# A change to a kernel

A Trainium2 kernel in Tile. Each change is traced through the code before it is run; then its result is given, and at the end why.

## The inputs

From the reference program:

~~~python
D_MODEL = 1024
BATCH = 1
SEQ = 512
DEPTH = 2
MLA_HEADS = 4
MLA_Q_LORA = 384
MLA_KV_LORA = 256
MLA_NOPE_DIM = 128
MLA_ROPE_DIM = 64
MLA_V_DIM = 128
MLA_WIDTH = MLA_HEADS * MLA_V_DIM
ROPE_THETA = 10000.0
Q_BLOCK = 128
MLSTM_HEADS = 4
MLSTM_HEAD_DIM = 64
MLSTM_WIDTH = MLSTM_HEADS * MLSTM_HEAD_DIM
MLSTM_CONV = 5
MLSTM_CHUNK = 64
FNET_GROUPS = 4
FNET_GROUP_DIM = 64
FNET_WIDTH = FNET_GROUPS * FNET_GROUP_DIM
MIX_WIDTH = MLA_WIDTH + MLSTM_WIDTH + FNET_WIDTH
IN_SPLITS = (MLA_Q_LORA, MLA_KV_LORA, MLA_ROPE_DIM, MLSTM_WIDTH, MLSTM_WIDTH, MLSTM_WIDTH, 4 * MLSTM_HEADS, FNET_WIDTH)
D_IN = MLA_Q_LORA + MLA_KV_LORA + MLA_ROPE_DIM + 3 * MLSTM_WIDTH + 4 * MLSTM_HEADS + FNET_WIDTH
D_FF = 2816
PLE_DIM = 256
EPS = 1e-6
kernel_name = 'hybrid_mla_mlstm_fnet_macaron_encoder'
~~~

The reference program's inputs, by name, type and shape:

~~~text
x: float32 [1, 512, 1024]
p: float32 [2, 1, 512, 256]
positions: int32 [1, 512]
ffn1_norm: float32 [2, 1024]
ffn1_w_gate: float32 [2, 1024, 2816]
ffn1_w_up: float32 [2, 1024, 2816]
ffn1_w_down: float32 [2, 2816, 1024]
mix_norm: float32 [2, 1024]
w_in: float32 [2, 1024, 1744]
mla_q_norm: float32 [2, 384]
mla_w_uq: float32 [2, 384, 768]
mla_kv_norm: float32 [2, 256]
mla_w_ukv: float32 [2, 256, 1024]
mlstm_conv_w: float32 [2, 5, 256]
mlstm_conv_b: float32 [2, 256]
mlstm_w_q: float32 [2, 4, 64, 64]
mlstm_w_k: float32 [2, 4, 64, 64]
mlstm_i_bias: float32 [2, 2, 4]
mlstm_f_bias: float32 [2, 2, 4]
mlstm_head_norm: float32 [2, 256]
mlstm_skip: float32 [2, 256]
fnet_w: float32 [2, 4, 64, 64]
fnet_b: float32 [2, 256]
w_out: float32 [2, 1024, 1024]
ffn2_norm: float32 [2, 1024]
ffn2_w_gate: float32 [2, 1024, 2816]
ffn2_w_up: float32 [2, 1024, 2816]
ffn2_w_down: float32 [2, 2816, 1024]
ple_gate_norm: float32 [2, 1024]
ple_w_gate: float32 [2, 1024, 1024]
ple_w_proj: float32 [2, 256, 1024]
ple_post_norm: float32 [2, 1024]
final_norm: float32 [1024]
~~~

## The kernel

This version passes the check below.

~~~python
import math
from contextlib import ExitStack
import numpy as np
import concourse.bass as bass
import concourse.tile as tile
from concourse import mybir
from concourse._compat import with_exitstack
F32 = mybir.dt.float32
F32R = mybir.dt.float32r
I32 = mybir.dt.int32
AF = mybir.ActivationFunctionType
ALU = mybir.AluOpType
AX = mybir.AxisListType
P = 128
L = 2
D = 1024
T = 512
NT = T // P
NK = D // P
DFF = 2816
NF = DFF // P
QL = 384
KVL = 256
NH = 4
PLE = 256
EPS = 1e-6
HALF = T // 2
NB = HALF + 2
CHUNK = 8 * P
MLA_SCALE = (128 + 64) ** -0.5
_G = {}
_off = 0
for _n, _w in (("ffn1", 8), ("mix", 8), ("ffn2", 8), ("pleg", 8), ("post", 8), ("qn", 3), ("kvn", 2),
               ("cw", 10), ("cb", 2), ("hn", 2), ("skip", 2), ("fb", 2), ("ifb", 16)):
    _G[_n] = (_off, _w)
    _off += _w
GW = _off
NG = L * GW + 8
C_ID = 0
C_ID2 = C_ID + P
C_DFT = C_ID2 + 64
C_INV = C_DFT + 2 * P
C_SGN = C_INV + 1
C_N = C_SGN + 1
TWO_PI = 2.0 * math.pi
_c1 = math.floor(TWO_PI * 2 ** 9) / 2 ** 9
_c2 = math.floor((TWO_PI - _c1) * 2 ** 21) / 2 ** 21
_c3 = TWO_PI - _c1 - _c2
CH = {}
_n = 0
def _chunks(name, count):
    global _n
    CH[name] = _n
    _n += count
_chunks("f1gu", 2 * NF)
_chunks("f1d", NF)
_chunks("inN", 3)
_chunks("inT", 10)
_chunks("inF", 2)
_chunks("small", 1)
_chunks("ukvv", 1)
_chunks("uqr", 1)
_chunks("ukq", NH)
_chunks("out", 8)
_chunks("f2gu", 2 * NF)
_chunks("f2d", NF)
_chunks("proj", 2)
_chunks("gate", 8)
NCH = _n
@with_exitstack
def trunk(ctx: ExitStack, tc, xT, pT, pos, W, gains, cst, dftc, out):
    nc = tc.nc
    pools = lambda name, bufs, **kw: ctx.enter_context(tc.tile_pool(name=name, bufs=bufs, **kw))
    cp = pools("cp", 1)
    hp = pools("hp", 1)
    xp = pools("xp", 1)
    wp = pools("wp", 3)
    sp = pools("sp", 2)
    ps = pools("ps", 4, space=bass.MemoryType.PSUM)
    def bank(tag="ps"):
        return ps.tile([P, T], F32, tag=tag, name=tag)
    mm = nc.tensor.matmul
    V, S, G = nc.vector, nc.scalar, nc.gpsimd
    gv = cp.tile([P, NG], F32, name="gv")
    nc.scalar.dma_start(gv, gains)
    cs = cp.tile([P, C_N], F32, name="cs")
    ident = cs[:, C_ID:C_ID + P]
    ones = cp.tile([P, 1], F32, name="ones")
    V.memset(ones, 1.0)
    identr = cp.tile([P, P], F32R, name="identr")
    ident2 = cp.tile([P, 64], F32R, name="ident2")
    mask = cp.tile([P, 2 * P], F32R, name="mask")
    def late_constants():
        S.copy(identr, ident)
        S.copy(ident2, cs[:, C_ID2:C_ID2 + 64])
        m = sp.tile([P, T], F32, tag="sq", name="m", bufs=1)[:, 0:2 * P]
        V.memset(m, 0.0)
        for d in range(2):
            b = m[:, d * P:(d + 1) * P]
            sgn = 1 if d == 0 else -1
            G.affine_select(b, b, pattern=[[sgn, P]], compare_op=ALU.is_ge, fill=-1e30, base=0, channel_multiplier=-sgn)
        S.copy(mask, m)
    def gcol(l, name, i=0):
        o, _ = _G[name]
        c = l * GW + o + i
        return gv[:, c:c + 1]
    def lo_of(lo, x, hi):
        V.tensor_tensor(lo, x, hi.bitcast(F32), op=ALU.subtract)
    def split(hi, lo, x):
        S.copy(hi, x)
        lo_of(lo, x, hi)
    ahead = {}
    def stream(l, c, width=CHUNK):
        if (l, c) in ahead:
            return ahead.pop((l, c))
        raw = wp.tile([P, width], F32, tag="wraw", name="wraw", bufs=3)
        nc.sync.dma_start(raw, W[l, c, :, 0:width])
        hi = wp.tile([P, width], F32R, tag="whi", name="whi")
        lo = wp.tile([P, width], F32R, tag="wlo", name="wlo")
        split(hi, lo, raw)
        return hi, lo
    def mm3(o, wh, wl, xh, xl, first, last):
        mm(o, wh, xh, start=first, stop=False)
        mm(o, wh, xl, start=False, stop=False)
        mm(o, wl, xh, start=False, stop=last)
    def rsqrt(y, v, n):
        s = sp.tile([P, n], I32, tag="rs_i", name="rs_i")
        V.tensor_single_scalar(s, v.bitcast(I32), 1, op=ALU.arith_shift_right)
        g = sp.tile([P, n], I32, tag="rs_g", name="rs_g")
        V.tensor_scalar(g, s, -1.0, 1597463007.0, op0=ALU.mult, op1=ALU.add)
        g = g.bitcast(F32)
        for i in range(3):
            a = sp.tile([P, n], F32, tag="rs_a", name="rs_a")
            V.scalar_tensor_tensor(a, g, -0.5, g, op0=ALU.mult, op1=ALU.mult)
            V.tensor_tensor(a, a, v, op=ALU.mult)
            t = y if i == 2 else sp.tile([P, n], F32, tag="rs_y", name="rs_y")
            V.scalar_tensor_tensor(t, a, 1.5, g, op0=ALU.add, op1=ALU.mult)
            g = t
    class Norm:
        def __init__(self, n):
            self.n, self.acc = n, None
        def add(self, x):
            if self.acc is None:
                self.acc = sp.tile([P, T], F32, tag="sqacc", name="sqacc")
                S.activation(self.acc, x, AF.Square)
            else:
                sq = sp.tile([P, T], F32, tag="sq", name="sq", bufs=1)
                S.activation(sq, x, AF.Square)
                V.tensor_tensor(self.acc, self.acc, sq, op=ALU.add)
        def tok(self):
            pt = bank("pm")
            for c in range(NT):
                mm(pt[:, c:c + 1], self.acc[:, c * P:(c + 1) * P], ones, start=True, stop=True)
            var = sp.tile([P, NT], F32, tag="var", name="var")
            V.tensor_scalar(var, pt[:, 0:NT], 1.0 / self.n, EPS, op0=ALU.mult, op1=ALU.add)
            r = sp.tile([P, NT], F32, tag="rtok", name="rtok", bufs=4)
            rsqrt(r, var, NT)
            return r
        def bc(self, r, scale=1.0):
            pb = bank("pm")
            for c in range(NT):
                mm(pb[:, c * P:(c + 1) * P], r[:, c:c + 1].to_broadcast([P, P]), ident, start=True, stop=True)
            rb = sp.tile([P, T], F32, tag="rbc", name="rbc", bufs=3)
            S.activation(rb, pb, AF.Copy, scale=scale)
            return rb
    cosT = cp.tile([P, T], F32, name="cosT")
    sinT = cp.tile([P, T], F32, name="sinT")
    def rope_tables():
        def tile(tag, dt=F32, bufs=None):
            return sp.tile([P, T], dt, tag=tag, name="rope", bufs=bufs)
        pi = tile("sq", I32, 1)
        nc.scalar.dma_start(pi, pos)
        r = tile("rbc", bufs=3)
        V.tensor_copy(r, pi)
        V.tensor_scalar(r, r, cs[:, C_INV:C_INV + 1], None, op0=ALU.mult)
        k = tile("rbc", bufs=3)
        V.tensor_scalar(k, r, 1.0 / TWO_PI, None, op0=ALU.mult)
        big = 1.5 * 2.0 ** 23
        V.tensor_scalar(k, k, big, None, op0=ALU.add)
        V.tensor_scalar(k, k, -big, None, op0=ALU.add)
        k1 = tile("sqacc")
        big1 = 1.5 * 2.0 ** 34
        V.tensor_scalar(k1, k, big1, None, op0=ALU.add)
        V.tensor_scalar(k1, k1, -big1, None, op0=ALU.add)
        k0 = tile("sqacc")
        V.tensor_tensor(k0, k, k1, op=ALU.subtract)
        for m, cc in ((k1, _c1), (k0, _c1), (k1, _c2), (k0, _c2), (k, _c3)):
            V.scalar_tensor_tensor(r, m, -cc, r, op0=ALU.mult, op1=ALU.add)
        V.tensor_scalar(r, r, math.pi, -math.pi, op0=ALU.min, op1=ALU.max)
        sn = tile("sq", bufs=1)
        S.activation(sn, r, AF.Sin)
        S.activation(r, r, AF.Sin, scale=0.5)
        V.tensor_scalar(sinT, sn, cs[:, C_SGN:C_SGN + 1], None, op0=ALU.mult)
        V.tensor_tensor(r, r, r, op=ALU.mult)
        V.tensor_scalar(cosT, r, -2.0, 1.0, op0=ALU.mult, op1=ALU.add)
    h = hp.tile([P, NK, T], F32, name="h")
    class Stage:
        def __init__(self, g):
            self.g, self.norm = g, Norm(D)
            self.hi, self.lo = [None] * NK, [None] * NK
        def chunk(self, m, norm=True):
            xh = xp.tile([P, T], F32R, tag="xh", name="xh", bufs=NK)
            S.activation(xh, h[:, m], AF.Copy, scale=self.g(m))
            xl = xp.tile([P, T], F32R, tag="xl", name="xl", bufs=NK)
            V.scalar_tensor_tensor(xl, h[:, m], self.g(m), xh.bitcast(F32), op0=ALU.mult, op1=ALU.subtract)
            self.hi[m], self.lo[m] = xh, xl
            if norm:
                self.norm.add(h[:, m])
        def tok(self):
            self.rt = self.norm.tok()
        def bc(self):
            self.rb = self.norm.bc(self.rt)
    def blocks(o, hi, lo, st, base=0):
        for k in range(NK):
            b = slice((base + k) * P, (base + k + 1) * P)
            mm3(o, hi[:, b], lo[:, b], st.hi[k], st.lo[k], k == 0, k == NK - 1)
    def ffn(l, cgu, cd, st, nxt, first=False):
        with tc.tile_pool(name="ap", bufs=2) as ap:
            acts, todo = [], []
            ready = 2 if first else 0
            def gated(pg, pu):
                t = ap.tile([P, T], F32, tag="t", name="t")
                V.tensor_tensor(t, pg, st.rb, op=ALU.mult)
                S.activation(t, t, AF.Silu)
                a = ap.tile([P, T], F32, tag="a", name="a")
                V.tensor_tensor(a, pu, t, op=ALU.mult)
                ah = ap.tile([P, T], F32R, tag="ah", name="ah", bufs=NF)
                al = ap.tile([P, T], F32R, tag="al", name="al", bufs=NF)
                split(ah, al, a)
                acts.append((ah, al))
            for f in range(NF):
                ps2 = []
                for i in range(2):
                    wh, wl = stream(l, cgu + 2 * f + i)
                    ps2.append(bank("pm" if i else "ps"))
                    blocks(ps2[i], wh, wl, st)
                    if 2 * f + i == ready:
                        st.tok()
                    if 2 * f + i == ready + 1:
                        st.bc()
                todo.append(ps2)
                if 2 * f + 1 > ready:
                    for x in todo:
                        gated(*x)
                    todo = []
                if first and f == 3:
                    late_constants()
                    rope_tables()
            cur, at = None, -1
            for m in range(NK):
                py = bank("pm" if m % 2 else "ps")
                for f in range(NF):
                    b = m * NF + f
                    if b // 8 != at:
                        at = b // 8
                        cur = stream(l, cd + at)
                    c = slice((b % 8) * P, (b % 8 + 1) * P)
                    mm3(py, cur[0][:, c], cur[1][:, c], acts[f][0], acts[f][1], f == 0, f == NF - 1)
                y = ap.tile([P, T], F32, tag="t", name="t")
                V.tensor_tensor(y, py, st.rb, op=ALU.mult)
                V.scalar_tensor_tensor(h[:, m], y, 0.5, h[:, m], op0=ALU.mult, op1=ALU.add)
                nxt.chunk(m)
    def mix(l, st, nxt):
        with tc.tile_pool(name="mp", bufs=1) as mp:
            SLOTS = {"t2": 5, "tm": 3, "w1": 6, "sx": 4, "cx": 4, "m": 6, "hs": 2, "lat": 10}
            def t2(name, tag="t2", dt=F32):
                return mp.tile([P, T], dt, tag=tag, name=name, bufs=SLOTS[tag])
            def pair(name, tag):
                return t2(name + "h", tag, F32R), t2(name + "l", tag, F32R)
            def xpair():
                return (xp.tile([P, T], F32R, tag="xh", name="xh", bufs=NK),
                        xp.tile([P, T], F32R, tag="xl", name="xl", bufs=NK))
            def inT(i, tag="ps"):
                wh, wl = stream(l, CH["inT"] + i)
                pt = bank(tag)
                blocks(pt, wh, wl, st)
                return pt
            ys = [None] * NK
            def tokens(first, n, width, after=()):
                per = -(-NK // n)
                pns = [bank() for _ in range(NT)]
                for k in range(NK):
                    if k % per == 0:
                        wh, wl = stream(l, first + k // per, width * min(per, NK - k))
                    b = slice((k % per) * width, (k % per + 1) * width)
                    for c in range(NT):
                        ts = slice(c * P, (c + 1) * P)
                        xh, xl, pn = st.hi[k][:, ts], st.lo[k][:, ts], pns[c][:, 0:width]
                        mm(pn, xh, wh[:, b], start=k == 0, stop=False)
                        mm(pn, xh, wl[:, b], start=False, stop=False)
                        mm(pn, xl, wh[:, b], start=False, stop=k == NK - 1)
                    if k in after:
                        after[k]()
                return pns
            va = mp.tile([P, NT, NH, 65], F32, name="va")
            V.memset(va[:, :, :, 64:65], 1.0)
            g16 = mp.tile([P, NT, 16], F32, name="g16")
            o = l * GW + _G["ifb"][0]
            pns = tokens(CH["inN"], 3, 272, {3: st.tok, 6: st.bc})
            pmx = [inT(j, "pm") for j in range(2)]
            for c in range(NT):
                V.scalar_tensor_tensor(g16[:, c], pns[c][:, 256:272], st.rt[:, c:c + 1], gv[:, o:o + 16],
                                       op0=ALU.mult, op1=ALU.add)
                S.activation(va[:, c, :, 0:64], pns[c][:, 0:256].rearrange("p (h d) -> p h d", d=64), AF.Copy,
                             scale=st.rt[:, c:c + 1])
            plat = [inT(4), inT(5)]
            f8 = g16[:, :, 8:16]
            na = mp.tile([P, NT, 8], F32, name="na")
            V.scalar_tensor_tensor(na, f8, -1.0, f8, op0=ALU.mult, op1=ALU.min)
            S.activation(na, na, AF.Exp)
            S.activation(na, na, AF.Ln, bias=1.0)
            gp = mp.tile([P, NT, 2, 2, 32], F32, name="gp")
            V.memset(gp, 0.0)
            V.tensor_copy(gp[:, :, 0, :, 0:4], g16[:, :, 0:8].rearrange("p c (d h) -> p c d h", d=2))
            for d in range(2):
                V.scalar_tensor_tensor(gp[:, :, 1, d, 0:4], f8[:, :, 4 * d:4 * d + 4], 0.0, na[:, :, 4 * d:4 * d + 4],
                                       op0=ALU.min, op1=ALU.subtract)
            def row(name):
                return t2(name, "w1")[0:64]
            zrow = row("zrow")[:, 0:P]
            V.memset(zrow, 0.0)
            pq = bank("pm")
            for c in range(NT):
                nc.tensor.transpose(pq[:, c * P:(c + 1) * P], gp[:, c].rearrange("p q d h -> p (q d h)"), ident)
            iT, lfT = row("iT"), row("lfT")
            S.copy(iT, pq[0:64])
            S.copy(lfT, pq[64:128])
            mT, bT = row("mT"), row("bT")
            for d in range(2):
                q = slice(32 * d, 32 * d + 32)
                v = slice(None) if d == 0 else slice(None, None, -1)
                V.tensor_tensor_scan(mT[q, v], lfT[q, v], iT[q, v], 0.0, op0=ALU.add, op1=ALU.max)
                for c in range(NT):
                    bc, lc = bT[q, c * P:(c + 1) * P], lfT[q, c * P:(c + 1) * P]
                    V.tensor_tensor_scan(bc[:, v], zrow[q], lc[:, v], 0.0, op0=ALU.add, op1=ALU.add)
            mprev = mp.tile([64, NT], F32, name="mprev")
            V.memset(mprev, 0.0)
            m3 = mT.rearrange("p (c t) -> p c t", t=P)
            b3 = bT.rearrange("p (c t) -> p c t", t=P)
            V.tensor_copy(mprev[0:32, 1:NT], m3[0:32, 0:NT - 1, P - 1])
            V.tensor_copy(mprev[32:64, 0:NT - 1], m3[32:64, 1:NT, 0])
            blm = mp.tile([64, NT], F32, name="blm")
            V.tensor_tensor(blm[0:32], b3[0:32, :, P - 1], m3[0:32, :, P - 1], op=ALU.subtract)
            V.tensor_tensor(blm[32:64], b3[32:64, :, 0], m3[32:64, :, 0], op=ALU.subtract)
            dec = mp.tile([64, NT], F32, name="dec")
            V.tensor_tensor(dec, blm, mprev, op=ALU.add)
            S.activation(dec, dec, AF.Exp)
            qhl = mp.tile([P, T], F32R, name="qhl")
            rhl = mp.tile([P, T], F32R, name="rhl")
            qa, qb = t2("qa"), t2("qb")
            V.tensor_tensor(iT, iT, bT, op=ALU.subtract)
            V.tensor_tensor(bT, bT, mT, op=ALU.subtract)
            for z, d in ((iT, qhl), (bT, rhl)):
                S.copy(d[0:64], z)
                lo_of(d[64:128], z, d[0:64])
            V.tensor_scalar(qb[0:64], mT, -1.0, None, op0=ALU.mult)
            for q, z, w in ((qa, iT, blm), (qb[64:128], bT, mprev)):
                V.tensor_tensor(q[0:64].rearrange("p (c t) -> p c t", t=P), z.rearrange("p (c t) -> p c t", t=P),
                                w.unsqueeze(2).to_broadcast([64, NT, P]), op=ALU.add)
            cols = []
            for n, z in ((1, qa), (2, qb)):
                pq = bank("pm")
                w = 64 * n
                for c in range(NT):
                    nc.tensor.transpose(pq[:, c * w:(c + 1) * w], z[0:w, c * P:(c + 1) * P], ident[0:w, 0:w])
                src = pq[:, 0:NT * w].rearrange("p (c a d h) -> p c a d h", a=n, d=2, h=32)[:, :, :, :, 0:4]
                for a in range(n):
                    dst = mp.tile([P, NT, 2, 4], F32, name="col%d%d" % (n, a))
                    S.activation(dst, src[:, :, a], AF.Exp)
                    cols.append(dst)
            wsN, emN, wstN = cols
            pd = bank("pm")
            for j in range(4):
                for e in range(2):
                    r = 32 * (j // 2) + 2 * (j % 2) + e
                    mm(pd[64 * e:64 * e + 64, 4 * j:4 * j + 4], ident[0:64, r:r + 1].to_broadcast([64, 64]), dec,
                       start=True, stop=True)
            decN = mp.tile([P, 4, NT], F32, name="decN")
            V.tensor_copy(decN, pd[:, 0:16].rearrange("p (j c) -> p j c", c=NT))
            plat += [inT(6), inT(7)]
            xc, xcs, sg = [], [], []
            for j in range(2):
                mx = t2("mx")
                V.tensor_tensor(mx, pmx[j], st.rb, op=ALU.mult)
                acc = t2("cacc")
                V.tensor_scalar(acc, mx, gcol(l, "cw", 2 * 2 + j), None, op0=ALU.mult)
                for i in (0, 1, 3, 4):
                    a, b = max(0, 2 - i), T - max(0, i - 2)
                    V.scalar_tensor_tensor(acc[:, a:b], mx[:, a + i - 2:b + i - 2], gcol(l, "cw", 2 * i + j), acc[:, a:b],
                                           op0=ALU.mult, op1=ALU.add)
                x1 = t2("xc", "sx")
                S.activation(x1, acc, AF.Silu, bias=gcol(l, "cb", j))
                hl = pair("xc", "cx")
                split(hl[0], hl[1], x1)
                V.tensor_scalar(x1, x1, gcol(l, "skip", j), None, op0=ALU.mult)
                xc.append(x1)
                xcs.append(hl)
            swh, swl = stream(l, CH["small"], 768)
            qT, kT, kN = [], [], []
            for j in range(2):
                for i, dst in ((0, qT), (1, kT)):
                    b = slice((2 * i + j) * P, (2 * i + j + 1) * P)
                    pt = bank("pm")
                    mm3(pt, swh[:, b], swl[:, b], xcs[j][0], xcs[j][1], True, True)
                    r = t2("qk", "m")
                    if i == 0:
                        S.activation(r, pt, AF.Copy, scale=0.125)
                    else:
                        S.copy(r, pt)
                    dst.append(r)
                b = slice((2 + j) * P, (3 + j) * P)
                pt = bank("pm")
                for c in range(NT):
                    ts = slice(c * P, (c + 1) * P)
                    mm3(pt[:, ts], xcs[j][0][:, ts], xcs[j][1][:, ts], swh[:, b], swl[:, b], True, True)
                r = t2("kN", "m")
                S.copy(r, pt)
                kN.append(r)
            def latent_in(pts, width):
                nm, fs = Norm(width), []
                for pt in pts:
                    f = t2("lat")
                    V.tensor_tensor(f, pt, st.rb, op=ALU.mult)
                    nm.add(f)
                    fs.append(f)
                return nm, fs
            def latent_out(fs, rb, gname):
                out = []
                for j, f in enumerate(fs):
                    V.scalar_tensor_tensor(f, f, gcol(l, gname, j), rb, op0=ALU.mult, op1=ALU.mult)
                    out.append(pair("lat", "lat"))
                    split(*out[j], f)
                return out
            def rope(src):
                rot = t2("rot")
                for q in range(4):
                    nc.scalar.dma_start(rot[32 * q:32 * q + 32], src[32 * (q ^ 1):32 * (q ^ 1) + 32])
                V.tensor_tensor(src, src, cosT, op=ALU.mult)
                V.tensor_tensor(rot, rot, sinT, op=ALU.mult)
                V.tensor_tensor(src, src, rot, op=ALU.add)
                hl = pair("rope", "w1")
                split(*hl, src)
                return hl
            nk, fk = latent_in(plat[0:2], KVL)
            rk = nk.tok()
            kr = t2("kr")
            V.tensor_tensor(kr, plat[2], st.rb, op=ALU.mult)
            krh, krl = rope(kr)
            ck = latent_out(fk, nk.bc(rk), "kvn")
            Cst = [mp.tile([P, NT, 2, 65], F32, name="cst%d" % j) for j in range(2)]
            for d in range(2):
                order = (0, 1, 2) if d == 0 else (3, 2, 1)
                for j in range(2):
                    kw = t2("kw", "tm").rearrange("p (c h e) -> p c h e", c=NT, h=2)
                    V.tensor_tensor(kw, kN[j].rearrange("p (c h e) -> p c h e", c=NT, h=2),
                                    wsN[:, :, d, 2 * j:2 * j + 2].unsqueeze(3).to_broadcast([P, NT, 2, 64]), op=ALU.mult)
                    pu = bank("pm")
                    for i, c in enumerate(order):
                        for e in range(2):
                            mm(pu[64 * e:64 * e + 64, 65 * i:65 * i + 65], kw[:, c, e], va[:, c, 2 * j + e],
                               start=True, stop=True)
                    step = 1 if d == 0 else -1
                    for i, c in enumerate(order):
                        u = pu[:, 65 * i:65 * i + 65]
                        if i == 0:
                            V.tensor_copy(Cst[j][:, c + step, d], u)
                        else:
                            V.scalar_tensor_tensor(Cst[j][:, c + step, d], Cst[j][:, c, d],
                                                   decN[:, 2 * d + j, c:c + 1], u, op0=ALU.mult, op1=ALU.add)
            hs = [t2("hs", "hs") for _ in range(2)]
            for hd in range(NH):
                j, e = hd // 2, hd % 2
                er = slice(64 * e, 64 * e + 64)
                pS = bank("pm")
                for c in range(NT):
                    ts = slice(c * P, (c + 1) * P)
                    mm(pS[:, ts], kT[j][er, ts], qT[j][er, ts], start=True, stop=True)
                hN = mp.tile([P, 2, NT, 65], F32, tag="hN", name="hN", bufs=2)
                for d in range(2):
                    pr = bank("pm")
                    one = ident2[:, 32 * d + hd:32 * d + hd + 1].to_broadcast([P, P])
                    mm(pr, one, rhl, start=True, stop=False)
                    for c in range(NT):
                        ts = slice(c * P, (c + 1) * P)
                        mm(pr[:, ts], qhl[:, ts], one, start=False, stop=False)
                    mm(pr, identr, mask[:, d * P:(d + 1) * P].unsqueeze(1).to_broadcast([P, NT, P]), start=False, stop=True)
                    E = t2("E", "tm")
                    S.activation(E, pr, AF.Exp)
                    V.tensor_tensor(E, E, pS, op=ALU.mult)
                    po = bank("pm")
                    for c in range(NT):
                        mm(po[:, 65 * c:65 * c + 65], E[:, c * P:(c + 1) * P], va[:, c, hd], start=True, stop=True)
                    cc = (1, 2, 3) if d == 0 else (0, 1, 2)
                    for c in cc:
                        mm(po[:, 260 + 65 * (c - cc[0]):260 + 65 * (c - cc[0]) + 65], qT[j][er, c * P:(c + 1) * P],
                           Cst[j][er, c, d], start=True, stop=True)
                    ti = t2("ti", "tm")[:, 0:195].rearrange("p (c v) -> p c v", v=65)
                    V.tensor_tensor(ti, po[:, 260:455].rearrange("p (c v) -> p c v", v=65),
                                    wstN[:, cc[0]:cc[0] + 3, d, hd].unsqueeze(2).to_broadcast([P, 3, 65]), op=ALU.mult)
                    pi3 = po[:, 0:260].rearrange("p (c v) -> p c v", v=65)
                    V.tensor_tensor(hN[:, d, cc[0]:cc[0] + 3], pi3[:, cc[0]:cc[0] + 3], ti, op=ALU.add)
                    lone = 0 if d == 0 else 3
                    S.copy(hN[:, d, lone], pi3[:, lone])
                den = sp.tile([P, 2, NT], F32, tag="den", name="den")
                V.scalar_tensor_tensor(den, hN[:, :, :, 64], -1.0, hN[:, :, :, 64], op0=ALU.mult, op1=ALU.max)
                V.tensor_tensor(den, den, emN[:, :, :, hd].rearrange("p c d -> p d c"), op=ALU.max)
                V.reciprocal(den, den)
                V.tensor_tensor(hN[:, :, :, 0:64], hN[:, :, :, 0:64], den.unsqueeze(3).to_broadcast([P, 2, NT, 64]),
                                op=ALU.mult)
                V.tensor_tensor(hs[j].rearrange("p (c e d) -> p c e d", c=NT, e=2)[:, :, e], hN[:, 0, :, 0:64],
                                hN[:, 1, :, 0:64], op=ALU.add)
            zs = [pair("z%d" % i, "lat") for i in range(2)]
            wf = [stream(l, CH["inF"] + i) for i in range(2)]
            for c in range(NT):
                pn = bank()
                ts = slice(c * P, (c + 1) * P)
                for k in range(NK):
                    b = slice((k % 4) * 256, (k % 4 + 1) * 256)
                    wh, wl = wf[k // 4]
                    xh, xl = st.hi[k][:, ts], st.lo[k][:, ts]
                    mm(pn[:, 0:256], xh, wh[:, b], start=k == 0, stop=False)
                    mm(pn[:, 0:256], xh, wl[:, b], start=False, stop=False)
                    mm(pn[:, 0:256], xl, wh[:, b], start=False, stop=k == NK - 1)
                zh, zl = (z[:, (c % 2) * 256:(c % 2 + 1) * 256] for z in zs[c // 2])
                S.activation(zh, pn[:, 0:256], AF.Copy, scale=st.rt[:, c:c + 1])
                V.scalar_tensor_tensor(zl, pn[:, 0:256], st.rt[:, c:c + 1], zh.bitcast(F32),
                                       op0=ALU.mult, op1=ALU.subtract)
            dh, dl = [], []
            for i in range(2):
                raw = wp.tile([P, NT * NB], F32, tag="wraw", name="wraw", bufs=3)
                nc.sync.dma_start(raw, dftc[i])
                a = wp.tile([P, NT * NB], F32R, tag="whi", name="whi")
                b = wp.tile([P, NT * NB], F32R, tag="wlo", name="wlo")
                split(a, b, raw)
                dh.append(a)
                dl.append(b)
            fw = mp.tile([P, 2 * P], F32, name="fw")
            nc.sync.dma_start(fw, W[l, CH["small"], :, 512:768])
            pm = bank()
            for j in range(2):
                for i in range(2):
                    b = slice((2 * j + i) * P, (2 * j + i + 1) * P)
                    mm(pm[:, b], cs[:, C_DFT + i * P:C_DFT + (i + 1) * P], fw[:, j * P:(j + 1) * P], start=True, stop=True)
            mh, ml = pair("m", "w1")
            split(mh, ml, pm)
            for j in range(2):
                E2 = []
                for i in range(2):
                    mb = slice((2 * j + i) * P, (2 * j + i + 1) * P)
                    pu = bank()
                    for c in range(NT):
                        b = slice(c * NB, (c + 1) * NB)
                        zb = slice((c % 2) * 256 + j * P, (c % 2) * 256 + (j + 1) * P)
                        zh, zl = zs[c // 2]
                        mm3(pu[:, 0:NB], zh[:, zb], zl[:, zb], dh[i][:, b], dl[i][:, b], c == 0, c == NT - 1)
                    uh, ul = pair("u", "w1")
                    split(uh[:, 0:NB], ul[:, 0:NB], pu[:, 0:NB])
                    pe = bank()
                    mm3(pe[:, 0:NB], mh[:, mb], ml[:, mb], uh[:, 0:NB], ul[:, 0:NB], True, True)
                    E2.append(pe)
                os = t2("os")
                S.copy(os[:, 0:NB], E2[1][:, 0:NB])
                y = t2("yf")
                fb = gcol(l, "fb", j)
                V.scalar_tensor_tensor(y[:, 0:HALF + 1], E2[0][:, 0:HALF + 1], fb, os[:, 0:HALF + 1],
                                       op0=ALU.add, op1=ALU.subtract)
                V.scalar_tensor_tensor(y[:, T - 1:HALF:-1], E2[0][:, 1:HALF], fb, os[:, 1:HALF],
                                       op0=ALU.add, op1=ALU.add)
                ys[6 + j] = pair("y", "cx")
                split(*ys[6 + j], y)
            plat += [inT(8), inT(9)]
            nq, fq = latent_in(plat[3:6], QL)
            po = [inT(2)]
            rq = nq.tok()
            po += [inT(3)]
            for j in range(2):
                s = t2("sg", "sx")
                V.tensor_tensor(s, po[j], st.rb, op=ALU.mult)
                S.activation(s, s, AF.Sigmoid)
                sg.append(s)
            cq = latent_out(fq, nq.bc(rq, MLA_SCALE), "qn")
            for j in range(2):
                h4 = hs[j].rearrange("p (g d) -> p g d", d=64)
                hv = t2("hv", "tm")
                S.activation(hv, hs[j], AF.Square)
                ssq = sp.tile([P, 2 * NT], F32, tag="ssq", name="ssq")
                V.tensor_reduce(ssq, hv.rearrange("p (g d) -> p g d", d=64), axis=AX.X, op=ALU.add)
                V.tensor_scalar(ssq, ssq, 1.0 / 64, EPS, op0=ALU.mult, op1=ALU.add)
                rr = sp.tile([P, 2 * NT], F32, tag="rr", name="rr")
                rsqrt(rr, ssq, 2 * NT)
                V.tensor_tensor(h4, h4, rr.unsqueeze(2).to_broadcast([P, 2 * NT, 64]), op=ALU.mult)
                pt = bank("pm")
                for c in range(NT):
                    nc.tensor.transpose(pt[:, c * P:(c + 1) * P], hs[j][:, c * P:(c + 1) * P], ident)
                y = t2("ym", "tm")
                V.scalar_tensor_tensor(y, pt, gcol(l, "hn", j), xc[j], op0=ALU.mult, op1=ALU.add)
                V.tensor_tensor(y, y, sg[j], op=ALU.mult)
                ys[4 + j] = pair("y", "sx")
                split(*ys[4 + j], y)
            def up(wh, wl, base, src):
                pt = bank()
                for j in range(len(src)):
                    b = slice((base + j) * P, (base + j + 1) * P)
                    mm3(pt, wh[:, b], wl[:, b], src[j][0], src[j][1], j == 0, j == len(src) - 1)
                return pt
            def ups(hd):
                wh, wl = stream(l, CH["ukq"] + hd, 640)
                k, q = xpair(), xpair()
                split(*k, up(wh, wl, 0, ck))
                split(*q, up(wh, wl, 2, cq))
                return k, q
            def rotary():
                wh, wl = stream(l, CH["uqr"], 768)
                for i in range(2):
                    f = t2("f")
                    S.copy(f, up(wh, wl, 3 * i, cq))
                    yield rope(f)
            def values():
                wh, wl = stream(l, CH["ukvv"])
                for c in range(NT):
                    pt = bank()
                    ts = slice(c * P, (c + 1) * P)
                    for j in range(2):
                        b = slice(j * T, (j + 1) * T)
                        mm3(pt, ck[j][0][:, ts], ck[j][1][:, ts], wh[:, b], wl[:, b], j == 0, j == 1)
                    v = xpair()
                    split(*v, pt)
                    yield v
            def scores(hd, k, q):
                (kh, kl), (qh, ql) = k, q
                er = slice(64 * (hd % 2), 64 * (hd % 2) + 64)
                Ps = []
                for c in range(NT):
                    ts = slice(c * P, (c + 1) * P)
                    pS = bank("pm")
                    mm3(pS, qh[:, ts], ql[:, ts], kh, kl, True, False)
                    q2, l2 = (z[er, ts] for z in qr[hd // 2])
                    mm(pS, q2, krh[er], start=False, stop=False)
                    mm(pS, q2, krl[er], start=False, stop=False)
                    mm(pS, l2, krh[er], start=False, stop=True)
                    mx = sp.tile([P, 1], F32, tag="mxs", name="mxs", bufs=4)
                    V.tensor_reduce(mx, pS, axis=AX.X, op=ALU.max, negate=True)
                    pr = t2("prob", "m")
                    sm = sp.tile([P, 1], F32, tag="sms", name="sms", bufs=4)
                    S.activation(pr, pS, AF.Exp, bias=mx, accum_out=sm)
                    V.reciprocal(sm, sm)
                    dg = mp.tile([P, P], F32, tag="dg", name="dg", bufs=NT)
                    V.tensor_scalar(dg, ident, sm, None, op0=ALU.mult)
                    Ps.append((pr, dg))
                return Ps
            def weighted(hd, Ps):
                py = bank()
                for kt in range(NT):
                    pt = bank()
                    for c in range(NT):
                        pr, dg = Ps[c]
                        mm(pt[:, c * P:(c + 1) * P], pr[:, kt * P:(kt + 1) * P], dg, start=True, stop=True)
                    ph, pl = pair("p", "t2")
                    split(ph, pl, pt)
                    b = slice(hd * P, (hd + 1) * P)
                    mm3(py, vs[kt][0][:, b], vs[kt][1][:, b], ph, pl, kt == 0, kt == NT - 1)
                ys[hd] = pair("y", "lat")
                split(*ys[hd], py)
            kq = ups(0)
            qr = list(rotary())
            vs = list(values())
            prev = scores(0, *kq)
            for hd in range(1, NH):
                cur = scores(hd, *ups(hd))
                weighted(hd - 1, prev)
                prev = cur
            weighted(NH - 1, prev)
            for m in range(NK):
                wh, wl = stream(l, CH["out"] + m)
                po = bank("pm" if m % 2 else "ps")
                ks = (6, 7, 4, 5, 0, 1, 2, 3)
                for i, k in enumerate(ks):
                    b = slice(k * P, (k + 1) * P)
                    mm3(po, wh[:, b], wl[:, b], ys[k][0], ys[k][1], i == 0, i == NK - 1)
                V.tensor_tensor(h[:, m], h[:, m], po, op=ALU.add)
                nxt.chunk(m)
    def ple(l, st, nxt):
        with tc.tile_pool(name="pp", bufs=2) as pp:
            raw = wp.tile([P, 2 * T], F32, tag="wraw", name="wraw", bufs=3)
            nc.sync.dma_start(raw, pT[l])
            ph = wp.tile([P, 2 * T], F32R, tag="whi", name="whi")
            pl = wp.tile([P, 2 * T], F32R, tag="wlo", name="wlo")
            split(ph, pl, raw)
            nm = Norm(D)
            es = []
            wj = None
            for m in range(NK):
                if m % 4 == 0:
                    wj = stream(l, CH["proj"] + m // 4)
                pe = bank("pm" if m % 2 else "ps")
                for j in range(2):
                    b = slice((2 * (m % 4) + j) * P, (2 * (m % 4) + j + 1) * P)
                    mm3(pe, wj[0][:, b], wj[1][:, b], ph[:, j * T:(j + 1) * T], pl[:, j * T:(j + 1) * T], j == 0, j == 1)
                if m == 3:
                    st.tok()
                if m == 6:
                    st.bc()
                e = pp.tile([P, T], F32, tag="e", name="e", bufs=NK)
                S.copy(e, pe)
                nm.add(e)
                es.append(e)
            pgs = []
            for m in range(NK):
                gh, gl = stream(l, CH["gate"] + m)
                pgs.append(bank("pm" if m % 2 else "ps"))
                blocks(pgs[m], gh, gl, st)
                if m == 0:
                    r = nm.tok()
                if m == 1:
                    rb = nm.bc(r)
                for i in ((), (0, 1), (m,))[min(m, 2)]:
                    V.scalar_tensor_tensor(es[i], es[i], gcol(l, "post", i), rb, op0=ALU.mult, op1=ALU.mult)
                    t = pp.tile([P, T], F32, tag="t", name="t")
                    V.tensor_tensor(t, pgs[i], st.rb, op=ALU.mult)
                    S.activation(t, t, AF.Sigmoid)
                    V.tensor_tensor(t, t, es[i], op=ALU.mult)
                    V.tensor_tensor(h[:, i], h[:, i], t, op=ALU.add)
                    nxt(i)
    def stage(l, name):
        return Stage(lambda m: gcol(l, name, m))
    st = stage(0, "ffn1")
    for m in range(NK):
        nc.scalar.dma_start(h[:, m], xT[:, m])
        st.chunk(m, norm=False)
        if m in (0, 2, 4):
            c = CH["f1gu"] + m // 2
            ahead[0, c] = stream(0, c)
    nc.scalar.dma_start(cs, cst)
    for m in range(NK):
        st.norm.add(h[:, m])
    for l in range(L):
        s_mix, s_f2, s_pl = stage(l, "mix"), stage(l, "ffn2"), stage(l, "pleg")
        ffn(l, CH["f1gu"], CH["f1d"], st, s_mix, l == 0)
        mix(l, s_mix, s_f2)
        ffn(l, CH["f2gu"], CH["f2d"], s_f2, s_pl)
        if l + 1 < L:
            st = stage(l + 1, "ffn1")
            ple(l, s_pl, st.chunk)
        else:
            nm = Norm(D)
            ple(l, s_pl, lambda m: nm.add(h[:, m]))
            rb = nm.bc(nm.tok())
            for m in range(NK):
                V.scalar_tensor_tensor(h[:, m], h[:, m], gv[:, L * GW + m:L * GW + m + 1], rb, op0=ALU.mult, op1=ALU.mult)
                (nc.sync if m % 2 else nc.scalar).dma_start(out[:, m], h[:, m])
def _lhs(w):
    k, m = w.shape
    return w.reshape(k // P, P, m // P, P).transpose(2, 1, 0, 3).reshape(m // P, P, k)
def _rhs(w):
    k, n = w.shape
    return w.reshape(k // P, P, n).transpose(1, 0, 2).reshape(P, -1)
def _cols(v):
    return v.reshape(-1, P).T
def _pack(a):
    W = np.zeros((L, NCH, P, CHUNK), np.float32)
    gains = np.zeros((P, NG), np.float32)
    for l in range(L):
        def put(name, i, blk):
            W[l, CH[name] + i, :, :blk.shape[1]] = blk
        for n in ("1", "2"):
            g, u = _lhs(a[f"ffn{n}_w_gate"][l]), _lhs(a[f"ffn{n}_w_up"][l])
            for f in range(NF):
                put(f"f{n}gu", 2 * f, g[f])
                put(f"f{n}gu", 2 * f + 1, u[f])
            d = _lhs(a[f"ffn{n}_w_down"][l]).reshape(NK, P, NF, P).transpose(1, 0, 2, 3).reshape(P, NF, CHUNK)
            for f in range(NF):
                put(f"f{n}d", f, d[:, f])
        w = a["w_in"][l]
        o = np.cumsum([0, QL, KVL, 64, 256, 256, 256, 16, 256])
        cq, ckv, kr, mx, mv, mo, mif, fin = (w[:, o[i]:o[i + 1]] for i in range(8))
        r = _rhs(np.concatenate([mv, mif], 1))
        put("inN", 0, r[:, 0:816])
        put("inN", 1, r[:, 816:1632])
        put("inN", 2, r[:, 1632:])
        tiles = _lhs(np.concatenate([mx, mo, ckv, kr, kr, cq], 1))
        for i in range(10):
            put("inT", i, tiles[i])
        r = _rhs(fin)
        put("inF", 0, r[:, :CHUNK])
        put("inF", 1, r[:, CHUNK:])
        w = a["mla_w_uq"][l].reshape(QL, NH, 192)
        w = np.concatenate([w[:, :, 128:].reshape(QL, 256), w[:, :, :128].reshape(QL, 512)], 1)
        t = _lhs(w)
        put("uqr", 0, np.concatenate([t[0], t[1]], 1))
        w = a["mla_w_ukv"][l].reshape(KVL, NH, 256)
        tk = _lhs(w[:, :, :128].reshape(KVL, 512))
        for hd in range(NH):
            put("ukq", hd, np.concatenate([tk[hd], t[2 + hd]], 1))
        put("ukvv", 0, _rhs(w[:, :, 128:].reshape(KVL, 512)))
        for i, n in enumerate(("mlstm_w_q", "mlstm_w_k", "fnet_w")):
            for hd in range(NH):
                e = 64 * (hd % 2)
                c = (2 * i + hd // 2) * P + e
                W[l, CH["small"], e:e + 64, c:c + 64] = a[n][l][hd]
        t = _lhs(a["w_out"][l])
        for m in range(NK):
            put("out", m, t[m])
        t = _lhs(a["ple_w_proj"][l])
        for i in range(2):
            put("proj", i, np.concatenate(list(t[4 * i:4 * i + 4]), 1))
        t = _lhs(a["ple_w_gate"][l])
        for m in range(NK):
            put("gate", m, t[m])
        for n, v in (("ffn1", a["ffn1_norm"][l]), ("mix", a["mix_norm"][l]), ("ffn2", a["ffn2_norm"][l]),
                     ("pleg", a["ple_gate_norm"][l]), ("post", a["ple_post_norm"][l]), ("qn", a["mla_q_norm"][l]),
                     ("kvn", a["mla_kv_norm"][l]), ("cw", a["mlstm_conv_w"][l].reshape(-1)),
                     ("cb", a["mlstm_conv_b"][l]), ("hn", a["mlstm_head_norm"][l]), ("skip", a["mlstm_skip"][l]),
                     ("fb", a["fnet_b"][l])):
            c, w = _G[n]
            gains[:, l * GW + c:l * GW + c + w] = _cols(v)
        c, w = _G["ifb"]
        gains[:, l * GW + c:l * GW + c + w] = np.concatenate(
            [a["mlstm_i_bias"][l].reshape(-1), a["mlstm_f_bias"][l].reshape(-1)])[None]
    gains[:, L * GW:] = _cols(a["final_norm"])
    return W, gains
def _constants():
    cst = np.zeros((P, C_N), np.float64)
    cst[:, C_ID:C_ID + P] = np.eye(P)
    cst[:, C_ID2:C_ID2 + 64] = np.tile(np.eye(64), (2, 1))
    j = np.arange(64)
    a = 2 * np.pi * ((j[:, None] * j[None]) % 64) / 64
    for i, f in enumerate((np.cos(a), np.sin(a))):
        for e in (0, 64):
            cst[e:e + 64, C_DFT + i * P + e:C_DFT + i * P + e + 64] = f / math.sqrt(64 * T)
    inv = np.float32(1.0) / np.power(10000.0, np.arange(0, 64, 2) / 64).astype(np.float32)
    p = np.arange(P)
    cst[:, C_INV] = inv[p % 32]
    cst[:, C_SGN] = np.where(p % 64 < 32, -1, 1)
    t, f = np.arange(T), np.arange(NB)
    a = 2 * np.pi * ((t[:, None] * f[None]) % T) / T
    dft = np.stack([_rhs(np.cos(a)), _rhs(np.sin(a))]).astype(np.float32)
    return cst.astype(np.float32), dft
def kernel(**inputs):
    import concourse.bacc as _bacc
    import concourse.tile as _tile
    from concourse.bass_utils import run_bass_kernel_spmd as _run
    a = {k: np.asarray(v) for k, v in inputs.items()}
    W, gains = _pack(a)
    cst, dft = _constants()
    arrays = {
        "xT": np.ascontiguousarray(a["x"][0].T.reshape(NK, P, T).transpose(1, 0, 2)),
        "pT": np.ascontiguousarray(a["p"][:, 0].transpose(0, 2, 1).reshape(L, 2, P, T).transpose(0, 2, 1, 3)
                                   .reshape(L, P, 2 * T)),
        "pos": np.ascontiguousarray(np.broadcast_to(a["positions"][0][None], (P, T))),
        "W": W, "gains": gains, "cst": cst, "dftc": dft,
    }
    nc = _bacc.Bacc("TRN2", target_bir_lowering=False, num_devices=1)
    args = [nc.dram_tensor(f"in_{n}", v.shape, mybir.dt.from_np(v.dtype), kind="ExternalInput").ap()
            for n, v in arrays.items()]
    args.append(nc.dram_tensor("out_0", (P, NK, T), F32, kind="ExternalOutput").ap())
    with _tile.TileContext(nc) as tc:
        trunk(tc, *args)
    r = _run(nc, [{f"in_{n}": v for n, v in arrays.items()}], core_ids=[0])
    got = np.asarray(r.results[0]["out_0"])
    return np.ascontiguousarray(got.transpose(1, 0, 2).reshape(D, T).T)[None]
~~~

## The check

Each version is built for the chip and then run in the instruction-level simulator with its race detector on. The run must end, and the outputs must be finite and agree with the reference within bounds. A version can fail by a data race, a semaphore race, a deadlock, NaN or inf, wrong values, a read of memory that it has not written, or a refusal by the build. The simulator fills memory that was never written with NaN and refuses most reads of bytes that still belong to an earlier tile. Tile gives a tile its slot at its first write; tiles of one tag take their slots in the order in which the code first writes them, while other ready work may be reordered; a deadlock over slots is found when the kernel is built.

## Change 1, to the kernel above

~~~diff
--- before.py
+++ after.py
@@ -509,7 +509,7 @@
                                 op=ALU.mult)
                 V.tensor_tensor(hs[j].rearrange("p (c e d) -> p c e d", c=NT, e=2)[:, :, e], hN[:, 0, :, 0:64],
                                 hN[:, 1, :, 0:64], op=ALU.add)
-            zs = [pair("z%d" % i, "lat") for i in range(2)]
+            zs = [pair("z%d" % i, "cx") for i in range(2)]
             wf = [stream(l, CH["inF"] + i) for i in range(2)]
             for c in range(NT):
                 pn = bank()
@@ -525,49 +525,6 @@
                 S.activation(zh, pn[:, 0:256], AF.Copy, scale=st.rt[:, c:c + 1])
                 V.scalar_tensor_tensor(zl, pn[:, 0:256], st.rt[:, c:c + 1], zh.bitcast(F32),
                                        op0=ALU.mult, op1=ALU.subtract)
-            dh, dl = [], []
-            for i in range(2):
-                raw = wp.tile([P, NT * NB], F32, tag="wraw", name="wraw", bufs=3)
-                nc.sync.dma_start(raw, dftc[i])
-                a = wp.tile([P, NT * NB], F32R, tag="whi", name="whi")
-                b = wp.tile([P, NT * NB], F32R, tag="wlo", name="wlo")
-                split(a, b, raw)
-                dh.append(a)
-                dl.append(b)
-            fw = mp.tile([P, 2 * P], F32, name="fw")
-            nc.sync.dma_start(fw, W[l, CH["small"], :, 512:768])
-            pm = bank()
-            for j in range(2):
-                for i in range(2):
-                    b = slice((2 * j + i) * P, (2 * j + i + 1) * P)
-                    mm(pm[:, b], cs[:, C_DFT + i * P:C_DFT + (i + 1) * P], fw[:, j * P:(j + 1) * P], start=True, stop=True)
-            mh, ml = pair("m", "w1")
-            split(mh, ml, pm)
-            for j in range(2):
-                E2 = []
-                for i in range(2):
-                    mb = slice((2 * j + i) * P, (2 * j + i + 1) * P)
-                    pu = bank()
-                    for c in range(NT):
-                        b = slice(c * NB, (c + 1) * NB)
-                        zb = slice((c % 2) * 256 + j * P, (c % 2) * 256 + (j + 1) * P)
-                        zh, zl = zs[c // 2]
-                        mm3(pu[:, 0:NB], zh[:, zb], zl[:, zb], dh[i][:, b], dl[i][:, b], c == 0, c == NT - 1)
-                    uh, ul = pair("u", "w1")
-                    split(uh[:, 0:NB], ul[:, 0:NB], pu[:, 0:NB])
-                    pe = bank()
-                    mm3(pe[:, 0:NB], mh[:, mb], ml[:, mb], uh[:, 0:NB], ul[:, 0:NB], True, True)
-                    E2.append(pe)
-                os = t2("os")
-                S.copy(os[:, 0:NB], E2[1][:, 0:NB])
-                y = t2("yf")
-                fb = gcol(l, "fb", j)
-                V.scalar_tensor_tensor(y[:, 0:HALF + 1], E2[0][:, 0:HALF + 1], fb, os[:, 0:HALF + 1],
-                                       op0=ALU.add, op1=ALU.subtract)
-                V.scalar_tensor_tensor(y[:, T - 1:HALF:-1], E2[0][:, 1:HALF], fb, os[:, 1:HALF],
-                                       op0=ALU.add, op1=ALU.add)
-                ys[6 + j] = pair("y", "cx")
-                split(*ys[6 + j], y)
             plat += [inT(8), inT(9)]
             nq, fq = latent_in(plat[3:6], QL)
             po = [inT(2)]
@@ -661,10 +618,58 @@
                     mm3(py, vs[kt][0][:, b], vs[kt][1][:, b], ph, pl, kt == 0, kt == NT - 1)
                 ys[hd] = pair("y", "lat")
                 split(*ys[hd], py)
+            def spectral():
+                dh, dl = [], []
+                for i in range(2):
+                    raw = wp.tile([P, NT * NB], F32, tag="wraw", name="wraw", bufs=3)
+                    nc.sync.dma_start(raw, dftc[i])
+                    a = wp.tile([P, NT * NB], F32R, tag="whi", name="whi")
+                    b = wp.tile([P, NT * NB], F32R, tag="wlo", name="wlo")
+                    split(a, b, raw)
+                    dh.append(a)
+                    dl.append(b)
+                fw = mp.tile([P, 2 * P], F32, name="fw")
+                nc.sync.dma_start(fw, W[l, CH["small"], :, 512:768])
+                pm = bank()
+                for j in range(2):
+                    for i in range(2):
+                        b = slice((2 * j + i) * P, (2 * j + i + 1) * P)
+                        mm(pm[:, b], cs[:, C_DFT + i * P:C_DFT + (i + 1) * P], fw[:, j * P:(j + 1) * P], start=True, stop=True)
+                mh, ml = pair("m", "hs")
+                split(mh, ml, pm)
+                yf = []
+                for j in range(2):
+                    E2 = []
+                    for i in range(2):
+                        mb = slice((2 * j + i) * P, (2 * j + i + 1) * P)
+                        pu = bank()
+                        for c in range(NT):
+                            b = slice(c * NB, (c + 1) * NB)
+                            zb = slice((c % 2) * 256 + j * P, (c % 2) * 256 + (j + 1) * P)
+                            zh, zl = zs[c // 2]
+                            mm3(pu[:, 0:NB], zh[:, zb], zl[:, zb], dh[i][:, b], dl[i][:, b], c == 0, c == NT - 1)
+                        uh, ul = pair("u", "tm")
+                        split(uh[:, 0:NB], ul[:, 0:NB], pu[:, 0:NB])
+                        pe = bank()
+                        mm3(pe[:, 0:NB], mh[:, mb], ml[:, mb], uh[:, 0:NB], ul[:, 0:NB], True, True)
+                        E2.append(pe)
+                    os = t2("os")
+                    S.copy(os[:, 0:NB], E2[1][:, 0:NB])
+                    y = t2("yf")
+                    fb = gcol(l, "fb", j)
+                    V.scalar_tensor_tensor(y[:, 0:HALF + 1], E2[0][:, 0:HALF + 1], fb, os[:, 0:HALF + 1],
+                                           op0=ALU.add, op1=ALU.subtract)
+                    V.scalar_tensor_tensor(y[:, T - 1:HALF:-1], E2[0][:, 1:HALF], fb, os[:, 1:HALF],
+                                           op0=ALU.add, op1=ALU.add)
+                    yf.append(y)
+                for j in range(2):
+                    ys[6 + j] = pair("y", "cx")
+                    split(*ys[6 + j], yf[j])
             kq = ups(0)
             qr = list(rotary())
             vs = list(values())
             prev = scores(0, *kq)
+            spectral()
             for hd in range(1, NH):
                 cur = scores(hd, *ups(hd))
                 weighted(hd - 1, prev)
~~~

### Trace

1. The hunks in order.
 - Hunk 1: the two `zs` pairs move from tag `lat` (10 slots) to tag `cx` (4 slots).
 - Hunk 2: the inline Fourier block is removed from between the `zs` writes and `plat += [inT(8), inT(9)]`. It touched `wraw`/`whi`/`wlo`, `fw`, `ps` banks, `w1`, `t2` and `cx`.
 - Hunk 3: the block returns as `spectral()`, called after `scores(0, *kq)`. Pair `m` is now in `hs` (2 slots), pairs `u` in `tm` (3 slots), and the `cx` output pairs are made after both `j` trips from a list `yf`. No shape or slice of a matmul changes.

2. Tag `cx`, 4 slots. First writes in order: the `xcs` pairs (`hl = pair("xc", "cx")`, 4 tiles), the `zs` pairs (4 tiles), then `ys[6]` and `ys[7]` (4 tiles). Do the `zs` tiles find slots? The last readers of `xcs` are the q, k and kN `mm3` calls after `swh, swl = stream(l, CH["small"], 768)`, ahead of the head loop. All four slots come free without help from anything later.

3. Do `ys[6]` and `ys[7]` find slots? `zs` is last read by `mm3(pu[:, 0:NB], zh[:, zb], ...)`, at j=1, i=1, c=3. If the pair for j=0 were made inside the j loop, its split would want a slot while j=1 still reads all four z tiles. The new code keeps `yf.append(y)` and creates the pairs in a second loop, after the last `zs` read. Four releases serve four requests. A reorder cannot upset this, because no `pu` matmul depends on `ys[6]`.

4. The deferral keeps `yf[0]` alive longer in `t2` (5 slots). Spectral first-writes os0, yf0, os1, yf1. The peak is yf0, os1, yf1, and os0 too if its reads lag: 4. The latest older `t2` tiles are the latent `f` tiles (`t2("lat")` gives a name, so its tag is `t2`), then `f` and `rot` in `rotary`. The latent ones end in `latent_out`'s split, the rotary `f` in `rope`'s split and `rot` in the add before it, and none of them needs anything from spectral. Later `pair("p", "t2")` tiles can use the three slots that yf0 and yf1 leave, and the `yf` splits need only the `cx` slots of step 3. No cycle.

5. Tag `hs`, 2 slots. `hs = [t2("hs", "hs") for _ in range(2)]` fills both. Their readers are the Square, the in-place scaling through `h4`, and `nc.tensor.transpose(pt[...], hs[j][...], ident)`, for j=0 and 1. These stand before `kq = ups(0)`, so both precede `mh, ml = pair("m", "hs")` in the code. In the old position this tag would have been full; here it empties first. `mh` and `ml` stay until the last `pe` matmul, and nothing later in the layer uses `hs`. Tile orders each new write behind the old tile's reads.

6. Tag `tm`, 3 slots. Users before spectral: kw, E, ti, then hv0, ym0, hv1, ym1. The last ym ends with `split(*ys[4 + j], y)`. Spectral needs four `u` pairs. Trip 1 takes slots A and B. Trip 2 puts uh in C, and its ul waits for uh or ul of trip 1, both read by trip 1's `pe` matmul. Does that matmul wait on trip 2? It needs a bank, `mh` and `u` of trip 1 only. Trips 3 and 4 behave alike. Writes cover `0:NB` (258 of 512 columns) and reads use `uh[:, 0:NB]` and `ul[:, 0:NB]`, so no stale column is read.

7. Tag `w1`, 6 slots, loses `m` and `u`. It holds krh, krl and, from `rotary`, two more pairs: exactly 6, live through the last `scores`. Had `m` and `u` stayed in `w1` at the new place they would have waited for slots that krh, krl and `qr` keep. They do not: the tags are now `hs` and `tm`.

8. Tag `lat`, 10 slots. ck has 2 pairs = 4 and cq has 3 pairs = 6, total 10. The old `zs` tiles took four slots and had to leave first; now nothing intervenes. `ys[0]` in `weighted(0)` needs a slot while ck and cq are still read by `ups(2)` and `ups(3)`. Is that a cycle? `ups(2)` needs `xh`/`xl` slots freed by `scores(0)` and `scores(1)`, a weight slot and `ps` banks. The stuck py0, and py1 after it, leave two of four `ps` banks, which suffice for the pt tiles and the `up` outputs. `ups(3)` then ends the cq reads, and the splits proceed. Spectral ends ahead of this and holds no `lat` tile.

9. PSUM `ps`, 4 banks. At `plat += [inT(8), inT(9)]` three banks are held (inT 7, 8, 9) until `latent_in`. `po = [inT(2)]` takes the fourth, and `inT(3)` waits for a latent multiply. That sequence does not involve the moved block. In spectral, `pm` is freed by the `mh` split; then pu, pe, pu, pe for j=0 hold at most E2's first pe, pu and the second pe. os and y release the pes. Each output lies in one bank (258 fp32 = 1032 bytes), and each `mm3(..., True, True)` starts its own group. In the `pu` group the start comes only at c=0, within its own bank. Scores use tag `pm`, so they share no bank with a live `ps` tile.

10. Weight slots, `whi`/`wlo` 3 each. Order: wf0, wf1, inT 8, 9, 2, 3, ukq0, uqr, ukvv, dft0, dft1, ukq1. dft0 reuses ukq0's slot, dft1 uqr's, both read fully before `scores`. ukq1 takes ukvv's slot when `values` has finished. Does `values` depend on spectral? It needs `xh`/`xl` slots, 8 each. `st.hi`/`st.lo` have their last reads in `inT(3)`, and spectral reads no `st` tile. kq takes 2 and vs 4, so it completes. wf0 and wf1 are read only by the `zs` matmuls. `raw` of NT*NB = 1032 columns exceeds CHUNK = 1024 as it did; no tile size changes.

11. Names and first reads. `spectral` reads `zs`, `dftc`, `cs`, `W`, `ys` and `l` from enclosing scopes; `zh`, `zl`, `b`, `pm`, `os` and `y` are assigned locally before use. Columns of `zs[c // 2]` for c=0..3 are filled as 0:256 and 256:512, both halves written before spectral. `y` gets columns 0..256 and then 511 down to 257: full. `ys[6]` and `ys[7]` are set before the `ks` loop reads them.

12. Space and operands. `SLOTS` is unchanged, every tile of the touched tags is `[P, T]` at 4 bytes, and `fw` is the same size. F32R tiles in `hs` and `tm` are the same width as F32. No engine gains a kind of operand: VectorE reads PSUM through at most one tensor input, as in `E2[0]` with `os` in SBUF. The Trainium skill's PSUM page limits VectorE to one PSUM tensor input, and the `os` copy respects that.

13. Tag `m`, 6 slots. `scores(0)` holds four `prob` tiles and `scores(1)` needs four more, so two wait for `weighted(0)`'s transposing matmuls. Those need `ps` banks and `t2` slots, both of which spectral returns. `ys[0]` may be stuck on `lat`, but the first pt matmuls are not, so the probs free up.

14. Weighing. Every moved tile finds slots whose last readers stand earlier and are independent of it. The arithmetic is the same. The riskiest access is the write of `ys[6]` into `cx` while `zs` occupies all four slots; the separate loop after `yf.append(y)` closes it. The forecast is a pass.

Verdict before the run: it passes the check (chance of passing: 95 in 100).

### Result

The version passed the check.

## Why change 1 passed

A near version deadlocked:

~~~text
DeadlockException: Deadlock detected!
Tile whi_4252 (needed by I-4254, InstTensorCopy from kernel.py::110) is waiting for a slot of tag 'whi' (without tag= or offset=, a tile's tag is its name) of pool 'wp' (bufs=3); all of that tag's slots are held by whi_3983, whi_3989, whi_4108.
Tile mh_4000 (needed by I-4002, InstTensorCopy from kernel.py::110) is waiting for a slot of tag 'w1' of pool 'mp' (bufs=6); all of that tag's slots are held by ropeh_3099, ropeh_3843, ropeh_3867, ropel_3100, ropel_3844, ropel_3868.
[cut]
~~~

From that version to this one:

~~~diff
--- before.py
+++ after.py
@@ -636,5 +636,5 @@
                         b = slice((2 * j + i) * P, (2 * j + i + 1) * P)
                         mm(pm[:, b], cs[:, C_DFT + i * P:C_DFT + (i + 1) * P], fw[:, j * P:(j + 1) * P], start=True, stop=True)
-                mh, ml = pair("m", "w1")
+                mh, ml = pair("m", "hs")
                 split(mh, ml, pm)
                 yf = []
@@ -649,5 +649,5 @@
                             zh, zl = zs[c // 2]
                             mm3(pu[:, 0:NB], zh[:, zb], zl[:, zb], dh[i][:, b], dl[i][:, b], c == 0, c == NT - 1)
-                        uh, ul = pair("u", "w1")
+                        uh, ul = pair("u", "tm")
                         split(uh[:, 0:NB], ul[:, 0:NB], pu[:, 0:NB])
                         pe = bank()
~~~

The easiest place to break is the short-lived pairs of `spectral()`, which now runs after `rotary()` has filled tag `w1`. The slot counts come from the code: `SLOTS` gives `w1` 6, and `krh`, `krl` and the two `qr` pairs fill it. `krh` and `krl` are read in every `scores`; `qr[0]` is read until `scores(1)` and `qr[1]` until `scores(3)`, all after `spectral()`.

The near version put `mh` there. Its message says `mh_4000` waits while three `ropeh` and three `ropel` tiles hold the tag. It also shows `whi_4252` waiting behind three held `whi` tiles. Two of them are likely the DFT weights, kept until the last `pu` matmul, and the waiting one likely belongs to a later `ups`. The third held one is likely head 1's `ukq` weights, whose `up` outputs take `ps` banks only after those of `spectral()`. That closes the cycle: the rope tiles leave only after later scores, which likely need `ps` banks or weight slots behind `spectral()`; the rest of the message is cut.

`pair("m", "hs")` takes two slots whose last readers, the transposes of `hs[j]`, stand before `ups(0)`. `pair("u", "tm")` rotates through 3 slots, freed by the last `ym` work and then by each trip's `pe` matmul. The `cx` outputs are made after the last read of `zs`, so they wait for nothing later.

The rule comes from the slot rule under "The check" and the message: a tile's slot must be freed by work that does not depend on that tile.

The trace in hindsight. Step 7 decided it, with 5 and 6 for the new tags.
False details:
- Step 7: "exactly 6, live through the last `scores`". The `qr[0]` pair is last read in `scores(1)`; only `krh`, `krl` and the `qr[1]` pair, four tiles, last to `scores(3)`.
- Step 8: `ups(2)` needs slots "freed by `scores(0)` and `scores(1)`". `vs` takes 4 of 8, head 0 takes 2 and head 1 takes 2, so head 2 needs only those of `scores(0)`; head 3 needs those of `scores(1)`.
- Step 13: "the first pt matmuls are not, so the probs free up". The first half is true but does not give the second: each `pr` is read in all four `kt` trips. They can all run because `py` gets a bank at its first `mm3`, and no `pt` or `py` matmul of `weighted(0)` waits for the slots of `ys[0]`.

The pass settles the slot doubts of steps 2 to 10 and 13 in the build; it settles nothing about the chip.

To carry over. When a block with temporary tiles is moved later in a kernel, check for each of its tags which tiles hold the slots at the new place and whether their last readers come after the block; here `w1` was full of rope tiles needed by later scores, while `hs` and `tm` were free to reuse.
